# A change to a kernel

A Trainium2 kernel in Tile. Each change is traced through the code before it is run; then its result is given, and at the end why.

## The inputs

From the reference program:

~~~python
D_MODEL = 1024
BATCH = 1
SEQ = 4096
DEPTH = 1
DEC_BATCH = 8
DEC_SEQ = 1
PAST_LEN = 8192
PAGE_SIZE = 128
POOL_WINDOWS = (2, 4, 8, 16)
POOL_GROUPS = len(POOL_WINDOWS)
POOL_WIDTH = D_MODEL // 2
POOL_GROUP_DIM = POOL_WIDTH // POOL_GROUPS
POOL_STATE_ROWS = max(POOL_WINDOWS) - 1
HEAD_DIM = 64
N_Q_HEADS = (D_MODEL // 2) // HEAD_DIM
N_KV_HEADS = 2
GQA_GROUP = N_Q_HEADS // N_KV_HEADS
ATTN_WIDTH = N_Q_HEADS * HEAD_DIM
KV_WIDTH = N_KV_HEADS * HEAD_DIM
WINDOW = 128
N_BUCKETS = 32
MAX_DISTANCE = 128
RMS_EPS = 1e-6
IN_COLS = 2 * POOL_WIDTH + 2 * ATTN_WIDTH + 2 * KV_WIDTH + 2 * D_MODEL
kernel_name = "gated_pool_swa_hybrid_step"
_first_inputs = setup_inputs
_narrow_inputs = setup_inputs
_drawn_inputs = setup_inputs
def setup_inputs(seed: int = 0) -> dict:
    key = jax.random.key(seed)
    ks = jax.random.split(key, 15)
    nrm = lambda k, shape, s: jax.random.normal(k, shape, jnp.float32) * s
    return {
        "x_prompt": nrm(ks[0], (BATCH, SEQ, D_MODEL), 1.0),
        "x_sample": nrm(ks[1], (DEC_BATCH, DEC_SEQ, D_MODEL), 1.0),
        "cache_k": nrm(ks[2], (DEPTH, DEC_BATCH, WINDOW, N_KV_HEADS, HEAD_DIM), 1.0),
        "cache_v": nrm(ks[3], (DEPTH, DEC_BATCH, WINDOW, N_KV_HEADS, HEAD_DIM), 1.0),
        "state_pool": nrm(ks[4], (DEPTH, DEC_BATCH, POOL_STATE_ROWS, POOL_WIDTH), 1.0),
        "rel_bias": nrm(ks[5], (N_BUCKETS, N_Q_HEADS), 0.5),
        "g_norm": 1.0 + nrm(ks[6], (DEPTH, D_MODEL), 0.02),
        "w_in": nrm(ks[7], (DEPTH, D_MODEL, IN_COLS), D_MODEL ** -0.5),
        "pool_w_grp": nrm(ks[8], (DEPTH, POOL_GROUPS, POOL_GROUP_DIM, POOL_GROUP_DIM), POOL_GROUP_DIM ** -0.5),
        "pool_scale": 1.0 + nrm(ks[9], (DEPTH, POOL_WIDTH), 0.02),
        "attn_sinks": nrm(ks[10], (DEPTH, N_Q_HEADS), 1.0),
        "w_br_pool": nrm(ks[11], (DEPTH, POOL_WIDTH, D_MODEL), POOL_WIDTH ** -0.5),
        "w_br_attn": nrm(ks[12], (DEPTH, ATTN_WIDTH, D_MODEL), ATTN_WIDTH ** -0.5),
        "w_out": nrm(ks[13], (DEPTH, D_MODEL, D_MODEL), D_MODEL ** -0.5),
        "g_final": 1.0 + nrm(ks[14], (D_MODEL,), 0.02),
    }
def setup_inputs(seed=0):
    import zlib
    import numpy as np
    out = dict(_first_inputs(seed))
    spreads = {}
    factors = {}
    for name, (base, spread) in spreads.items():
        noise = np.random.default_rng([zlib.crc32(name.encode()), seed]).standard_normal(out[name].shape)
        drawn = base * np.exp(spread * noise) if base else spread * noise
        out[name] = jnp.asarray(drawn.astype(out[name].dtype))
    for name, factor in factors.items():
        out[name] = (out[name] * factor).astype(out[name].dtype)
    return out
def setup_inputs(seed=0):
    out = dict(_narrow_inputs(seed))
    wider = {'g_norm': 3.07, 'pool_scale': 12.0, 'attn_sinks': 12.0, 'g_final': 3.23}
    for name, times in wider.items():
        mean = out[name].mean()
        out[name] = (mean + times * (out[name] - mean)).astype(out[name].dtype)
    return out
def setup_inputs(seed=0):
    import zlib
    import numpy as np
    out = dict(_drawn_inputs(seed))
    spreads = {}
    factors = {'rel_bias': 2.903, 'attn_sinks': 2.803}
    for name, (base, spread) in spreads.items():
        noise = np.random.default_rng([zlib.crc32(name.encode()), seed]).standard_normal(out[name].shape)
        drawn = base * np.exp(spread * noise) if base else spread * noise
        out[name] = jnp.asarray(drawn.astype(out[name].dtype))
    for name, factor in factors.items():
        out[name] = (out[name] * factor).astype(out[name].dtype)
    return out
~~~

## The kernel

This version passes the check below.

~~~python
import math
from contextlib import ExitStack
import numpy as np
import concourse.bass as bass
import concourse.tile as tile
from concourse import mybir
from concourse.masks import make_identity
F32 = mybir.dt.float32
F32R = mybir.dt.float32r
AF = mybir.ActivationFunctionType
ALU = mybir.AluOpType
AX = mybir.AxisListType
PSUM = bass.MemoryType.PSUM
DRAM = bass.MemoryType.DRAM
P = 128
SEQ = 4096
D = 1024
KT = D // P
T = 512
NCH = SEQ // T
NB = T // P
NS = 8
CS = 1
TP = T + NS
NH = 8
HD = 64
WIN = (2, 4, 8, 16)
NEG = -1.0e30
EPS = 1e-6
NACT = 1
W_U, W_Z, W_Q, W_K, W_V, W_A, W_GP, W_BR, W_GA, W_O = 0, 4, 8, 12, 13, 14, 18, 26, 34, 42
FILL = [
    [("a", 0), ("a", 1)],
    [("a", 2), ("a", 3)],
    [("u", 0)],
    [("z", 0)],
    [("y", 0), ("u", 1)],
    [("z", 1)],
    [("y", 1), ("u", 2), ("z", 2)],
    [("y", 2), ("u", 3), ("z", 3)],
]
def split_kernel(ctx, tc, i, o):
    nc = tc.nc
    mm = nc.tensor.matmul
    cp = ctx.enter_context(tc.tile_pool(name="cp", bufs=1))
    sp = ctx.enter_context(tc.tile_pool(name="sp", bufs=2))
    pp = ctx.enter_context(tc.tile_pool(name="pp", bufs=1, space=PSUM))
    dp = ctx.enter_context(tc.tile_pool(name="dp", bufs=1, space=DRAM))
    cnt = [0]
    def const(shape, dt, name):
        return cp.tile(shape, dt, tag=name, name=name)
    def st(shape, tag, bufs, dt=F32, nm=None):
        cnt[0] += 1
        return sp.tile(shape, dt, tag=tag, name=f"{nm or tag}_{cnt[0]}", bufs=bufs)
    def ps_mm(w):
        cnt[0] += 1
        return pp.tile([P, w], F32, tag="mm", name=f"mm_{cnt[0]}", bufs=5)
    def ps_tp(shape):
        cnt[0] += 1
        return pp.tile(shape, F32, tag="tp", name=f"tp_{cnt[0]}", bufs=2)
    big = lambda shape, dt, nm: st(shape, "big", 8, dt, nm)
    tmp = lambda w=TP: st([P, w], "t2", 5)
    ident = const([P, P], F32, "ident")
    make_identity(nc, ident)
    ones = const([P, 1], F32, "ones")
    nc.vector.memset(ones, 1.0)
    nhalf = const([P, 8], F32, "nhalf")
    nc.scalar.mul(nhalf, ones.to_broadcast([P, 8]), -0.5)
    gn = const([P, KT], F32, "gn")
    gf = const([P, KT], F32, "gf")
    psc = const([P, 4], F32, "psc")
    cf = const([P, 4, 16], F32, "cf")
    skb = const([P, NH], F32, "skb")
    sk64 = const([64, 1], F32, "sk64")
    xs0 = const([P, KT, NS], F32, "xs0")
    def load_rest():
        nc.sync.dma_start(out=gf, in_=i["gf"])
        nc.sync.dma_start(out=psc, in_=i["psc"])
        nc.vector.tensor_scalar(out=psc, in0=psc, scalar1=0.5, scalar2=None, op0=ALU.mult)
        nc.sync.dma_start(out=cf, in_=i["cf"])
        nc.sync.dma_start(out=xs0, in_=i["xs"])
        sinks = i["sinks"]
        nc.sync.dma_start(out=skb, in_=bass.AP(tensor=sinks.tensor, offset=sinks.offset, ap=[[0, P], [1, NH]]))
        for b in range(NS):
            nc.sync.dma_start(
                out=sk64[b * NH:(b + 1) * NH, :],
                in_=bass.AP(tensor=sinks.tensor, offset=sinks.offset, ap=[[1, NH], [1, 1]]))
    wgh = const([P, 4, P], F32R, "wgh")
    wgl = const([P, 4, P], F32R, "wgl")
    xnh = const([P, KT, TP], F32R, "xnh")
    xnl = const([P, KT, TP], F32R, "xnl")
    kh2 = const([P, 2, P + T], F32R, "kh2")
    kl2 = const([P, 2, P + T], F32R, "kl2")
    vs = const([P, NB + 1, 2, P], F32R, "vs")
    carry = const([P, 4, 16], F32, "carry")
    nc.vector.memset(carry, 0.0)
    bias = const([P, NH, 2 * P], F32, "bias")
    bias64 = const([64, P], F32, "bias64")
    def wsplit(idx):
        raw = st([P, KT, P], "wr", 3)
        nc.sync.dma_start(out=raw, in_=i["wall"][idx])
        wh = st([P, KT, P], "wh", 3, F32R)
        wl = st([P, KT, P], "wl", 3, F32R)
        nc.scalar.copy(wh, raw)
        nc.vector.tensor_tensor(out=wl, in0=raw, in1=wh.bitcast(F32), op=ALU.subtract)
        return wh, wl
    def mm3(ps, wh, wl, w0, nk, rhs, start=True, stop=True):
        for k in range(nk):
            rh, rl = rhs(k)
            mm(ps, lhsT=wh[:, w0 + k, :], rhs=rh, start=start and k == 0, stop=False)
            mm(ps, lhsT=wh[:, w0 + k, :], rhs=rl, start=False, stop=False)
            mm(ps, lhsT=wl[:, w0 + k, :], rhs=rh, start=False, stop=stop and k == nk - 1)
    def lo(out, a, hi):
        nc.vector.tensor_tensor(out=out, in0=a, in1=hi.bitcast(F32), op=ALU.subtract)
    def segs(c):
        return [(0, 260), (260, TP)] if c == CS else [(0, T)]
    def project(c, wh, wl, a, b):
        ps = ps_mm(b - a)
        mm3(ps, wh, wl, 0, KT, lambda k: (xnh[:, k, a:b], xnl[:, k, a:b]))
        if c:
            return ps
        t = tmp(T)
        nc.vector.tensor_tensor(out=t, in0=ps, in1=rs0, op=ALU.mult)
        return t
    def proj(c, idx, evac):
        wh, wl = head.pop(idx, None) or wsplit(idx)
        for a, b in segs(c):
            evac(project(c, wh, wl, a, b), a, b)
    def rstd_tok(c, acc):
        rs = st([P, 8], "rs", 3)
        ssp = ps_tp([P, 8])
        for t in range(NB):
            mm(ssp[:, t:t + 1], lhsT=acc[:, t * P:(t + 1) * P], rhs=ones, start=True, stop=True)
        cols = [(P, 0, NB)]
        if c == CS:
            mm(ssp[0:NS, NB:NB + 1], lhsT=acc[:, T:TP], rhs=ones, start=True, stop=True)
            cols.append((NS, NB, NB + 1))
        for p, a, b in cols:
            nc.vector.tensor_scalar(out=rs[0:p, a:b], in0=ssp[0:p, a:b], scalar1=1.0 / D, scalar2=EPS,
                                    op0=ALU.mult, op1=ALU.add)
            nc.gpsimd.tensor_tensor(out=rs[0:p, a:b], in0=rs[0:p, a:b], in1=nhalf[0:p, a:b], op=ALU.pow)
        return rs
    def rstd_bc(c, rs, rsb=None):
        rbp = ps_tp([P, T])
        for t in range(NB):
            nc.tensor.transpose(rbp[:, t * P:(t + 1) * P], rs[:, t:t + 1].to_broadcast([P, P]), ident)
        if rsb is None:
            rsb = st([P, TP], "rsb", 1)
        nc.scalar.copy(rsb[:, 0:T], rbp)
        if c == CS:
            s3 = ps_tp([P, 8])
            nc.tensor.transpose(s3, rs[0:NS, NB:NB + 1].to_broadcast([NS, P]), ident[0:NS, 0:NS])
            nc.scalar.copy(rsb[:, T:TP], s3)
        return rsb
    state = {}
    def prep_sq(c, kk):
        if kk == 0:
            state["acc"] = st([P, TP], "acc", 1)
        acc = state["acc"]
        xt = st([P, 2, T], "xt", 2)
        nc.sync.dma_start(out=xt, in_=i["xt"][c, :, 2 * kk:2 * kk + 2, :])
        nc.scalar.activation(out=xt, in_=xt, func=AF.Square)
        if kk == 0:
            nc.gpsimd.tensor_tensor(out=acc[:, 0:T], in0=xt[:, 0, :], in1=xt[:, 1, :], op=ALU.add)
        else:
            nc.gpsimd.tensor_tensor(out=acc[:, 0:T], in0=acc[:, 0:T], in1=xt[:, 0, :], op=ALU.add)
            nc.gpsimd.tensor_tensor(out=acc[:, 0:T], in0=acc[:, 0:T], in1=xt[:, 1, :], op=ALU.add)
        if kk == 3:
            if c == CS:
                sq = st([P, KT, NS], "xsq", 1)
                nc.scalar.activation(out=sq, in_=xs0, func=AF.Square)
                nc.vector.tensor_reduce(out=acc[:, T:TP], in_=sq.rearrange("p k b -> p b k"),
                                        axis=AX.X, op=ALU.add)
    def prep_xn(c, kk):
        rsb = state["rsb"]
        xt = st([P, 2, T], "xt", 2)
        nc.sync.dma_start(out=xt, in_=i["xt"][c, :, 2 * kk:2 * kk + 2, :])
        nc.gpsimd.tensor_tensor(out=xt, in0=xt, in1=rsb[:, 0:T].unsqueeze(1).to_broadcast([P, 2, T]),
                                op=ALU.mult)
        for e in range(2):
            k = 2 * kk + e
            nc.scalar.activation(out=xnh[:, k, 0:T], in_=xt[:, e, :], func=AF.Identity, scale=gn[:, k:k + 1])
            nc.vector.scalar_tensor_tensor(out=xnl[:, k, 0:T], in0=xt[:, e, :], scalar=gn[:, k:k + 1],
                                           in1=xnh[:, k, 0:T].bitcast(F32), op0=ALU.mult, op1=ALU.subtract)
        if kk == 3 and c == CS:
            xs = st([P, KT, NS], "xsn", 1)
            nc.vector.tensor_tensor(out=xs, in0=xs0, in1=rsb[:, T:TP].unsqueeze(1).to_broadcast([P, KT, NS]),
                                    op=ALU.mult)
            nc.vector.tensor_tensor(out=xs, in0=xs, in1=gn.unsqueeze(2).to_broadcast([P, KT, NS]), op=ALU.mult)
            nc.scalar.copy(xnh[:, :, T:TP], xs)
            lo(xnl[:, :, T:TP], xs, xnh[:, :, T:TP])
    def attn_scores(c, qs, b, g):
        first = c == 0 and b == 0
        k0 = P if first else 0
        L = st([P, 4, 2 * P + 2], "L", 2)
        mx = st([P, 4], "mx", 2)
        nc.vector.tensor_copy(out=L[:, :, 2 * P], in_=skb[:, 4 * g:4 * g + 4])
        for hp in range(2):
            cnt[0] += 1
            S = pp.tile([P, 2, 2 * P], F32, tag="mm", name=f"S_{cnt[0]}", bufs=5)
            for jj in range(2):
                j = 2 * hp + jj
                lhs = qs[g][:, j, b * P:(b + 1) * P]
                mm(S[:, jj, k0:], lhsT=lhs, rhs=kh2[:, g, b * P + k0:b * P + 2 * P], start=True, stop=False)
                mm(S[:, jj, k0:], lhsT=lhs, rhs=kl2[:, g, b * P + k0:b * P + 2 * P], start=False, stop=True)
            for jj in range(2):
                j = 2 * hp + jj
                h = 4 * g + j
                nc.vector.tensor_tensor_reduce(
                    out=L[:, j, k0:2 * P], in0=S[:, jj, k0:], in1=bias[:, h, k0:], scale=1.0,
                    scalar=skb[:, h:h + 1], op0=ALU.add, op1=ALU.max, accum_out=mx[:, j:j + 1])
        nm = st([P, 4], "nm", 2)
        nc.vector.tensor_scalar(out=nm, in0=mx, scalar1=-1.0, scalar2=None, op0=ALU.mult)
        den = st([P, 4], "den", 2)
        for j in range(4):
            nc.scalar.activation(out=L[:, j, k0:2 * P + 1], in_=L[:, j, k0:2 * P + 1], func=AF.Exp,
                                 bias=nm[:, j:j + 1], accum_out=den[:, j:j + 1])
        rc = st([P, 4], "rc", 2)
        nc.vector.reciprocal(out=rc, in_=den)
        for j in range(4):
            if j < NACT:
                nc.scalar.activation(out=L[:, j, k0:2 * P], in_=L[:, j, k0:2 * P], func=AF.Identity,
                                     scale=rc[:, j:j + 1])
            else:
                nc.vector.tensor_scalar(out=L[:, j, k0:2 * P], in0=L[:, j, k0:2 * P], scalar1=rc[:, j:j + 1],
                                        scalar2=None, op0=ALU.mult)
        return L
    def attn_tr(c, b, g, L):
        kbs = [1] if c == 0 and b == 0 else [0, 1]
        pth = st([P, 2, 4, P], "pth", 2, F32R)
        ptl = st([P, 2, 4, P], "ptl", 2, F32R)
        for kb in kbs:
            tp = ps_tp([P, 4, P])
            for j in range(4):
                nc.tensor.transpose(tp[:, j, :], L[:, j, kb * P:(kb + 1) * P], ident)
            nc.scalar.copy(pth[:, kb], tp)
            lo(ptl[:, kb], tp, pth[:, kb])
        return kbs, pth, ptl
    def attn_pv(b, g, kbs, pth, ptl, ya):
        cnt[0] += 1
        pv = pp.tile([P, T], F32, tag="pv", name=f"pv_{cnt[0]}", bufs=1)
        for n, kb in enumerate(kbs):
            for m, pt in enumerate((pth, ptl)):
                mm(pv, lhsT=vs[:, b + kb, g, :], rhs=pt[:, kb].rearrange("p j q -> p (j q)"),
                   start=n == 0 and m == 0, stop=n == len(kbs) - 1 and m == 1)
        r = slice(g * HD, (g + 1) * HD)
        z = slice((1 - g) * HD, (2 - g) * HD)
        nc.scalar.copy(ya[r, 0:T], pv[z, :])
        nc.vector.tensor_tensor(out=ya[r, 0:T], in0=pv[r, :], in1=ya[r, 0:T], op=ALU.add)
    def attn_out(b, ya, sza, yah, yal):
        s = slice(b * P, (b + 1) * P)
        y3 = ya[:, 0:T].rearrange("p (j q) -> p j q", q=P)
        nc.gpsimd.tensor_tensor(out=y3, in0=y3, in1=sza[:, :, s], op=ALU.mult)
        nc.scalar.copy(yah[:, :, s], y3)
        lo(yal[:, :, s], y3, yah[:, :, s])
    def sample_attn(qb, kv, sza, yah, yal):
        kext, vext = kv[:, 0], kv[:, 1]
        qb3 = qb.rearrange("p (b r) -> p b r", r=72)
        sps = ps_tp([64, P])
        for b in range(NS):
            mm(sps, lhsT=qb[:, b * 64:b * 64 + 64], rhs=kext[:, b, :], start=b == 0, stop=b == NS - 1)
        L = st([64, P + 2], "sL", 1)
        nc.gpsimd.tensor_copy(out=L[:, P:P + 1], in_=sk64)
        mx = st([64, 1], "smx", 1)
        nc.vector.tensor_tensor_reduce(out=L[:, 0:P], in0=sps, in1=bias64, scale=1.0, scalar=sk64,
                                       op0=ALU.add, op1=ALU.max, accum_out=mx)
        nc.vector.tensor_scalar(out=mx, in0=mx, scalar1=-1.0, scalar2=None, op0=ALU.mult)
        den = st([64, 1], "sden", 1)
        nc.scalar.activation(out=L[:, 0:P + 1], in_=L[:, 0:P + 1], func=AF.Exp, bias=mx, accum_out=den)
        nc.vector.reciprocal(out=den, in_=den)
        nc.vector.tensor_scalar(out=L[:, 0:P], in0=L[:, 0:P], scalar1=den, scalar2=0.5,
                                op0=ALU.mult, op1=ALU.mult)
        ptp = ps_tp([P, 64])
        nc.tensor.transpose(ptp, L[:, 0:P], ident[0:64, 0:64])
        pts = st([P, 64], "pts", 1)
        nc.vector.tensor_copy(pts, ptp)
        vk = st([P, 2, 4, P], "xt", 2)
        for hv in range(2):
            vp = ps_tp([P, 4, P])
            for b in range(4):
                nc.tensor.transpose(vp[:, b, :], vext[:, hv * 4 + b, :], ident)
            nc.vector.tensor_copy(vk[:, hv], vp)
        op = ps_tp([P, NS, NH])
        for b in range(NS):
            mm(op[:, b, :], lhsT=vk[:, b // 4, b % 4, :], rhs=pts[:, b * NH:(b + 1) * NH], start=True, stop=True)
        ya = st([P, 4, NS], "sya", 1)
        for g in range(2):
            r = slice(g * HD, (g + 1) * HD)
            nc.vector.tensor_tensor(out=ya[r], in0=op[r, :, 4 * g:4 * g + 4].rearrange("p b j -> p j b"),
                                    in1=sza[r, :, T:TP], op=ALU.mult)
        nc.scalar.copy(yah[:, :, T:TP], ya)
        lo(yal[:, :, T:TP], ya, yah[:, :, T:TP])
    def setup_rest():
        load_rest()
        bias_band(bias_rows())
        raw = st([P, 4, P], "xt", 2)
        nc.sync.dma_start(out=raw, in_=i["wg"])
        nc.scalar.copy(wgh, raw)
        lo(wgl, raw, wgh)
    def bias_rows():
        rw = const([33, 2, NS, NH], F32R, "rw")
        rbc = rb.unsqueeze(1).to_broadcast([33, NS, NH])
        nc.vector.tensor_copy(rw[:, 0], rbc)
        nc.vector.tensor_tensor(out=rw[:, 1], in0=rbc, in1=rw[:, 0].bitcast(F32), op=ALU.subtract)
        rsk = [big([P, 4, 383], F32, f"rsk{hv}") for hv in range(2)]
        for h in range(NH):
            rp = ps_tp([P, 384])
            for e in range(2):
                mm(rp, lhsT=rw[:, e, 0, h:h + 1].to_broadcast([33, P]), rhs=ohr, start=e == 0, stop=e == 1)
            nc.scalar.copy(rsk[h // 4][:, h % 4, :], rp[:, 0:383])
        b6 = ps_tp([64, P])
        for e in range(2):
            mm(b6, lhsT=rw[:, e].rearrange("p b h -> p (b h)"), rhs=ohr[:, 128:256], start=e == 0, stop=e == 1)
        nc.vector.tensor_copy(bias64, b6)
        return rsk
    def bias_band(rsk):
        sk = dp.tile([NH, P, 383], F32, tag="sk", name="sk")
        for hv in range(2):
            nc.sync.dma_start(out=sk[hv * 4:hv * 4 + 4].rearrange("h p c -> p h c"), in_=rsk[hv])
        s = sk[0:1, 0:1, 127:128]
        nc.sync.dma_start(out=bias, in_=bass.AP(tensor=s.tensor, offset=s.offset,
                                                ap=[[382, P], [P * 383, NH], [1, 2 * P]]))
    nc.sync.dma_start(out=gn, in_=i["gn"])
    x0 = [big([P, 4, T], F32, f"x0{e}") for e in range(2)]
    head = {}
    for kk in range(4):
        if kk < 2:
            head[W_K + kk] = wsplit(W_K + kk)
        for k in (2 * kk, 2 * kk + 1):
            nc.sync.dma_start(out=x0[k // 4][:, k % 4, :], in_=i["xt"][0, :, k, :])
    for k in range(KT):
        x = x0[k // 4][:, k % 4, :]
        nc.scalar.activation(out=xnh[:, k, 0:T], in_=x, func=AF.Identity, scale=gn[:, k:k + 1])
        nc.vector.scalar_tensor_tensor(out=xnl[:, k, 0:T], in0=x, scalar=gn[:, k:k + 1],
                                       in1=xnh[:, k, 0:T].bitcast(F32), op0=ALU.mult, op1=ALU.subtract)
    rb = const([33, NH], F32, "rb")
    nc.vector.memset(rb[32:33, :], NEG)
    nc.sync.dma_start(out=rb[0:32, :], in_=i["rb"])
    oh = st([P, T], "ya", 1)
    nc.sync.dma_start(out=oh[0:33, 0:384], in_=i["oh"])
    ohr = st([33, 384], "ph", 1, F32R)
    nc.gpsimd.tensor_copy(out=ohr, in_=oh[0:33, 0:384])
    acc0 = st([P, TP], "acc", 1)
    for k in range(KT):
        sq = acc0 if k == 0 else tmp()
        nc.scalar.activation(out=sq[:, 0:T], in_=x0[k // 4][:, k % 4, :], func=AF.Square)
        if k:
            nc.vector.tensor_tensor(out=acc0[:, 0:T], in0=acc0[:, 0:T], in1=sq[:, 0:T], op=ALU.add)
    def finish(c, rs, oy, n):
        rsb = rstd_bc(c, rs)
        for e in range(KT):
            q = e // 4
            y = oy[q][:, e % 4, 0:n]
            last = c == NCH - 1
            if last and e in (1, 4):
                nc.gpsimd.tensor_tensor(out=y, in0=y, in1=rsb[:, 0:n], op=ALU.mult)
            else:
                nc.vector.scalar_tensor_tensor(out=y, in0=y, scalar=gf[:, e:e + 1], in1=rsb[:, 0:n],
                                               op0=ALU.mult, op1=ALU.mult)
            if last:
                nc.sync.dma_start(out=o["y"][c, :, e, :], in_=y)
            elif e % 2 == 1:
                nc.sync.dma_start(out=o["y"][c, :, e - 1:e + 1, :], in_=oy[q][:, e % 4 - 1:e % 4 + 1, 0:T])
            if c == CS and e % 4 == 3:
                nc.sync.dma_start(out=o["ys"][:, 4 * q:4 * q + 4, :], in_=oy[q][:, :, T:TP])
    final = None
    rs0 = rstd_bc(0, rstd_tok(0, acc0), st([P, T], "uext", 1))
    for c in range(NCH):
        smp = c == CS
        qs = [big([P, 4, TP], F32R, f"q{g}") for g in range(2)]
        if smp:
            qb = st([P, NS * 72], "t2", 5)
            nc.gpsimd.memset(qb, 0.0)
            kv = big([P, 2, NS, P], F32, "kv")
            nc.sync.dma_start(out=kv[:, 0, :, 0:P - 1], in_=i["ck"][:, :, 1:P])
            nc.sync.dma_start(out=kv[:, 1, :, 0:P - 1], in_=i["cv"][:, :, 1:P])
            uext = st([P, 4, NS, 16], "uext", 1)
            for g in range(4):
                nc.sync.dma_start(out=uext[:, g, :, 0:15], in_=i["sp"][:, g])
        def q_evac(j):
            def f(ps, a, b):
                e = min(b, T)
                n = e - a
                for g in range(2):
                    r = slice(g * HD, (g + 1) * HD)
                    z = slice((1 - g) * HD, (2 - g) * HD)
                    nc.scalar.mul(qs[g][r, j, a:e], ps[r, 0:n], 0.125)
                    nc.vector.scalar_tensor_tensor(out=qs[g][z, j, a:e], in0=ps[r, 0:n], scalar=0.125,
                                                   in1=qs[g][r, j, a:e].bitcast(F32),
                                                   op0=ALU.mult, op1=ALU.subtract)
                    if b > T:
                        nc.scalar.mul(qb.rearrange("p (b r) -> p b r", r=72)[r, :, 4 * g + j],
                                      ps[r, n:n + NS], 0.125)
            return f
        def k_evac(ps, a, b):
            e = min(b, T)
            n = e - a
            s = slice(P + a, P + e)
            for g in range(2):
                r = slice(g * HD, (g + 1) * HD)
                for z in range(2):
                    nc.scalar.copy(kh2[z * HD:(z + 1) * HD, g, s], ps[r, 0:n])
                for z in range(2):
                    lo(kl2[z * HD:(z + 1) * HD, g, s], ps[r, 0:n], kh2[r, g, s])
            if b > T:
                nc.scalar.copy(kv[:, 0, :, P - 1], ps[:, n:n + NS])
            if c == NCH - 1:
                kf = st([P, P], "kf", 1)
                nc.scalar.copy(kf, ps[:, n - P:n])
                nc.sync.dma_start(out=o["nkp"], in_=kf)
        def v_evac(vf):
            def f(ps, a, b):
                e = min(b, T)
                nc.scalar.copy(vf[:, a:e], ps[:, 0:e - a])
                if b > T:
                    nc.scalar.copy(kv[:, 1, :, P - 1], ps[:, e - a:e - a + NS])
            return f
        def za_evac(j):
            def f(ps, a, b):
                t = tmp()
                nc.scalar.activation(out=t[:, 0:b - a], in_=ps, func=AF.Tanh, scale=0.5)
                nc.vector.scalar_tensor_tensor(out=sza[:, j, a:b], in0=t[:, 0:b - a], scalar=1.0, in1=ps,
                                               op0=ALU.add, op1=ALU.mult)
            return f
        if c:
            for t_ in (kh2, kl2):
                nc.gpsimd.tensor_copy(out=t_[:, :, 0:P], in_=t_[:, :, T:T + P].bitcast(F32))
            nc.gpsimd.tensor_copy(out=vs[:, 0], in_=vs[:, NB].bitcast(F32))
        proj(c, W_K, k_evac)
        vf = tmp()
        proj(c, W_V, v_evac(vf))
        if final:
            rs = rstd_tok(final[0], final[1])
        if c == NCH - 1:
            nc.sync.dma_start(out=o["nvp"], in_=vf[:, T - P:T])
        for j in range(4):
            proj(c, W_Q + j, q_evac(j))
            if j == 0:
                vt = ps_tp([P, NB, P])
                for b in range(NB):
                    nc.tensor.transpose(vt[:, b, :], vf[:, b * P:(b + 1) * P], ident)
                for g in range(2):
                    r = slice(g * HD, (g + 1) * HD)
                    z = slice((1 - g) * HD, (2 - g) * HD)
                    nc.scalar.mul(vs[:, 1:, g, r], vt[:, :, r], 0.5)
                    nc.vector.scalar_tensor_tensor(out=vs[:, 1:, g, z], in0=vt[:, :, r], scalar=0.5,
                                                   in1=vs[:, 1:, g, r].bitcast(F32),
                                                   op0=ALU.mult, op1=ALU.subtract)
            if final and j == 2:
                finish(final[0], rs, *final[2:])
        if c == 0:
            setup_rest()
        sza = big([P, 4, TP], F32, "sza")
        if smp:
            nc.sync.dma_start(out=o["nks"], in_=kv[:, 0])
            nc.sync.dma_start(out=o["nvs"], in_=kv[:, 1])
        yah = big([P, 4, TP], F32R, "yah")
        yal = big([P, 4, TP], F32R, "yal")
        yph = big([P, 4, TP], F32R, "yph")
        ypl = big([P, 4, TP], F32R, "ypl")
        def pool_u(g):
            w = WIN[g]
            u = st([P, 16 + T], "u", 1)
            def f(ps, a, b):
                e = min(b, T)
                nc.scalar.copy(u[:, 16 + a:16 + e], ps[:, 0:e - a])
                if b > T:
                    nc.scalar.copy(uext[:, g, :, 15], ps[:, e - a:e - a + NS])
            proj(c, W_U + g, f)
            nc.gpsimd.tensor_copy(out=u[:, 0:16], in_=carry[:, g, :])
            s, d = u, 1
            while d < w:
                s2 = tmp(16 + TP)
                nc.vector.tensor_tensor(out=s2[:, 2 * d - 1:16 + T], in0=s[:, 2 * d - 1:16 + T], in1=s[:, d - 1:16 + T - d],
                                        op=ALU.add)
                s, d = s2, 2 * d
            if c == 0:
                nc.vector.tensor_tensor(out=s[:, 16:32], in0=s[:, 16:32], in1=cf[:, g, :], op=ALU.mult)
            pl = s[:, 16:16 + TP]
            nc.vector.scalar_tensor_tensor(out=pl[:, 0:T], in0=pl[:, 0:T], scalar=1.0 / w, in1=u[:, 16:],
                                           op0=ALU.mult, op1=ALU.subtract)
            nc.gpsimd.tensor_copy(out=carry[:, g, :], in_=u[:, T:T + 16])
            if c == NCH - 1:
                nc.sync.dma_start(out=o["npp"][:, g, :], in_=u[:, T + 1:T + 16])
            n = T
            if smp:
                n = TP
                nc.vector.tensor_reduce(out=pl[:, T:TP], in_=uext[:, g, :, 16 - w:16], axis=AX.X, op=ALU.add)
                nc.vector.scalar_tensor_tensor(out=pl[:, T:TP], in0=pl[:, T:TP], scalar=1.0 / w,
                                               in1=uext[:, g, :, 15], op0=ALU.mult, op1=ALU.subtract)
                nc.sync.dma_start(out=o["nps"][:, g], in_=uext[:, g, :, 1:16])
            ph = st([P, TP], "ph", 1, F32R)
            pw = st([P, TP], "pw", 1, F32R)
            nc.scalar.copy(ph[:, 0:n], pl[:, 0:n])
            lo(pw[:, 0:n], pl[:, 0:n], ph[:, 0:n])
            return ph, pw
        def pool_z(g, ph, pw):
            szp = tmp()
            def f(ps, a, b):
                t = tmp()
                nc.scalar.activation(out=t[:, 0:b - a], in_=ps, func=AF.Tanh, scale=0.5)
                nc.vector.scalar_tensor_tensor(out=szp[:, a:b], in0=t[:, 0:b - a], scalar=1.0, in1=ps,
                                               op0=ALU.add, op1=ALU.mult)
            proj(c, W_Z + g, f)
            return g, ph, pw, szp
        def pool_y(g, ph, pw, szp):
            for a, b in segs(c):
                ps = ps_mm(b - a)
                mm(ps, lhsT=wgh[:, g, :], rhs=ph[:, a:b], start=True, stop=False)
                mm(ps, lhsT=wgh[:, g, :], rhs=pw[:, a:b], start=False, stop=False)
                mm(ps, lhsT=wgl[:, g, :], rhs=ph[:, a:b], start=False, stop=True)
                nc.vector.scalar_tensor_tensor(out=szp[:, a:b], in0=ps, scalar=psc[:, g:g + 1], in1=szp[:, a:b],
                                               op0=ALU.mult, op1=ALU.mult)
                nc.scalar.copy(yph[:, g, a:b], szp[:, a:b])
                lo(ypl[:, g, a:b], szp[:, a:b], yph[:, g, a:b])
        Lq = {}
        pvt = {}
        ptq = {}
        def tr_stage(hb):
            ptq[hb] = attn_tr(c, hb // 2, hb % 2, Lq.pop(hb))
        def pv_stage(hb):
            b, g = hb // 2, hb % 2
            if g == 0:
                pvt[b] = st([P, T], "ya", 1)
            attn_pv(b, g, *ptq.pop(hb), pvt[b])
            if g == 1:
                attn_out(b, pvt[b], sza, yah, yal)
        pend = {}
        for hb in range(2 * NB):
            if hb > 0:
                tr_stage(hb - 1)
            Lq[hb] = attn_scores(c, qs, hb // 2, hb % 2)
            if hb > 1:
                pv_stage(hb - 2)
            for what, g in FILL[hb]:
                if what == "a":
                    proj(c, W_A + g, za_evac(g))
                elif what == "u":
                    pend[g] = pool_u(g)
                elif what == "z":
                    pend[g] = pool_z(g, *pend[g])
                else:
                    pool_y(*pend.pop(g))
        tr_stage(2 * NB - 1)
        mh = [None, None]
        ml = [None, None]
        w = T if not smp else TP
        gts = {}
        def gate_half(j, idx):
            wt = wsplit(idx + j)
            t = tmp()
            for a, b in segs(c):
                nc.scalar.activation(out=t[:, a:b], in_=project(c, *wt, a, b), func=AF.Tanh, scale=0.5)
            gts.setdefault(j, []).append(t)
        def branch(j):
            br = wsplit(W_BR + j)
            t1, t2 = gts.pop(j)
            for t, w0, yh, yl in ((t1, 0, yph, ypl), (t2, 4, yah, yal)):
                for a, b in segs(c):
                    ps = ps_mm(b - a)
                    mm3(ps, *br, w0, 4, lambda k: (yh[:, k, a:b], yl[:, k, a:b]))
                    nc.vector.scalar_tensor_tensor(out=t[:, a:b], in0=t[:, a:b], scalar=1.0, in1=ps,
                                                   op0=ALU.add, op1=ALU.mult)
            nc.vector.tensor_tensor(out=t1[:, 0:w], in0=t1[:, 0:w], in1=t2[:, 0:w], op=ALU.add)
            if j % 4 == 0:
                mh[j // 4] = big([P, 4, TP], F32R, f"mh{j // 4}")
                ml[j // 4] = big([P, 4, TP], F32R, f"ml{j // 4}")
            h_, l_ = mh[j // 4][:, j % 4, 0:w], ml[j // 4][:, j % 4, 0:w]
            nc.scalar.mul(h_, t1[:, 0:w], 0.5)
            nc.vector.scalar_tensor_tensor(out=l_, in0=t1[:, 0:w], scalar=0.5, in1=h_.bitcast(F32),
                                           op0=ALU.mult, op1=ALU.subtract)
        gate_half(0, W_GP)
        pool_y(*pend.pop(3))
        pv_stage(2 * NB - 2)
        gate_half(0, W_GA)
        pv_stage(2 * NB - 1)
        if smp:
            sample_attn(qb, kv, sza, yah, yal)
        for j in range(KT):
            if c + 1 < NCH and j < 4:
                prep_sq(c + 1, j)
            if c + 1 < NCH and j == 5:
                state["rs"] = rstd_tok(c + 1, state["acc"])
            if c + 1 < NCH and j == 6:
                state["rsb"] = rstd_bc(c + 1, state["rs"])
            if j + 1 < KT:
                gate_half(j + 1, W_GP)
                if j == 0:
                    gate_half(j + 1, W_GA)
                    branch(j)
                    continue
                branch(j)
                gate_half(j + 1, W_GA)
            else:
                branch(j)
        oy = [None, None]
        acc = st([P, TP], "acc", 1)
        for e in range(KT):
            if e % 4 == 0:
                oy[e // 4] = big([P, 4, TP], F32, f"oy{e // 4}")
            if e % 2 == 0:
                xt = st([P, 2, T], "xt", 2)
                nc.sync.dma_start(out=xt, in_=i["xt"][c, :, e:e + 2, :])
            wh, wl = wsplit(W_O + e)
            for a, b in segs(c):
                ps = ps_mm(b - a)
                mm3(ps, wh, wl, 0, KT, lambda k: (mh[k // 4][:, k % 4, a:b], ml[k // 4][:, k % 4, a:b]))
                f = min(b, T)
                y = oy[e // 4]
                nc.vector.tensor_tensor(out=y[:, e % 4, a:f], in0=ps[:, 0:f - a], in1=xt[:, e % 2, a:f], op=ALU.add)
                if b > T:
                    nc.vector.tensor_tensor(out=y[:, e % 4, T:TP], in0=ps[:, f - a:], in1=xs0[:, e, :], op=ALU.add)
            n = TP if smp else T
            sq = acc if e == 0 else tmp()
            nc.scalar.activation(out=sq[:, 0:n], in_=y[:, e % 4, 0:n], func=AF.Square)
            if e:
                eng = nc.vector if c == NCH - 1 and e == KT - 1 else nc.gpsimd
                if c == NCH - 1 and e in (1, 4):
                    nc.scalar.activation(out=y[:, e % 4, 0:n], in_=y[:, e % 4, 0:n], func=AF.Identity,
                                         scale=gf[:, e:e + 1])
                eng.tensor_tensor(out=acc[:, 0:n], in0=acc[:, 0:n], in1=sq[:, 0:n], op=ALU.add)
            if c + 1 < NCH and e % 2 == 1:
                prep_xn(c + 1, e // 2)
        final = (c, acc, oy, n)
    finish(final[0], rstd_tok(final[0], final[1]), *final[2:])
def _bucket(rel):
    if rel < 16:
        return rel
    return min(31, 16 + int(math.log(rel / 16) / math.log(8) * 16))
def _layout(x_prompt, x_sample, cache_k, cache_v, state_pool, rel_bias, g_norm, w_in, pool_w_grp,
            pool_scale, attn_sinks, w_br_pool, w_br_attn, w_out, g_final):
    c = lambda a: np.ascontiguousarray(a)
    w_in, wbp, wba, w_out = w_in[0], w_br_pool[0], w_br_attn[0], w_out[0]
    hd = np.arange(HD)
    perm = np.concatenate([np.concatenate([j * HD + hd, (j + 4) * HD + hd]) for j in range(4)])
    def cols(w):
        return w.reshape(KT, P, -1, P).transpose(2, 1, 0, 3)
    order = np.concatenate([np.arange(0, 1024), 1024 + perm, np.arange(1536, 1792), 1792 + perm])
    br = np.concatenate([wbp, wba[perm]], axis=0)
    wall = np.concatenate([cols(w_in[:, order]), cols(w_in[:, 2304:3328]), cols(br),
                           cols(w_in[:, 3328:4352]), cols(w_out)], axis=0)
    oh = np.zeros((33, 384), np.float32)
    cf = np.zeros((P, 4, 16), np.float32)
    for n in range(384):
        rel = 255 - n
        oh[_bucket(rel) if 0 <= rel < 128 else 32, n] = 1.0
    for g, w in enumerate(WIN):
        cf[:, g, :] = np.float32(w) / np.minimum(np.arange(16) + 1, w).astype(np.float32)
    return {
        "xt": c(x_prompt[0].reshape(NCH, T, KT, P).transpose(0, 3, 2, 1)),
        "xs": c(x_sample[:, 0].reshape(NS, KT, P).transpose(2, 1, 0)),
        "ck": c(cache_k[0].reshape(NS, P, P).transpose(2, 0, 1)),
        "cv": c(cache_v[0].reshape(NS, P, P).transpose(2, 0, 1)),
        "sp": c(state_pool[0].reshape(NS, 15, 4, P).transpose(3, 2, 0, 1)),
        "rb": c(rel_bias), "oh": oh, "cf": cf,
        "gn": c(g_norm[0].reshape(KT, P).T), "gf": c(g_final.reshape(KT, P).T),
        "psc": c(pool_scale[0].reshape(4, P).T),
        "sinks": c(attn_sinks[0]),
        "wg": c(pool_w_grp[0].transpose(1, 0, 2)),
        "wall": c(wall),
    }
_OUTS = {"y": (NCH, P, KT, T), "ys": (P, KT, NS), "nkp": (P, P), "nvp": (P, P), "npp": (P, 4, 15),
         "nks": (P, NS, P), "nvs": (P, NS, P), "nps": (P, 4, NS, 15)}
def kernel(**inputs):
    import concourse.bacc as bacc
    from concourse.bass_utils import run_bass_kernel_spmd
    arrays = _layout(**{k: np.asarray(v) for k, v in inputs.items()})
    nc = bacc.Bacc("TRN2", target_bir_lowering=False, num_devices=1, dynamic_dma_scratch_size=1024)
    i = {k: nc.dram_tensor(f"in_{k}", a.shape, F32, kind="ExternalInput").ap() for k, a in arrays.items()}
    o = {k: nc.dram_tensor(f"out_{k}", s, F32, kind="ExternalOutput").ap() for k, s in _OUTS.items()}
    with tile.TileContext(nc) as tc, ExitStack() as ctx:
        split_kernel(ctx, tc, i, o)
    r = run_bass_kernel_spmd(nc, [{f"in_{k}": a for k, a in arrays.items()}], core_ids=[0]).results[0]
    g = {k: np.asarray(r[f"out_{k}"]) for k in _OUTS}
    y = g["y"].transpose(0, 3, 2, 1).reshape(1, SEQ, D)
    ys = g["ys"].transpose(2, 1, 0).reshape(NS, 1, D)
    kp = g["nkp"].T.reshape(1, 1, P, 2, HD)
    vp = g["nvp"].T.reshape(1, 1, P, 2, HD)
    pp = g["npp"].transpose(2, 1, 0).reshape(1, 1, 15, 512)
    ks = g["nks"].transpose(1, 2, 0).reshape(1, NS, P, 2, HD)
    vs = g["nvs"].transpose(1, 2, 0).reshape(1, NS, P, 2, HD)
    sp = g["nps"].transpose(2, 3, 1, 0).reshape(1, NS, 15, 512)
    return tuple(np.ascontiguousarray(a) for a in (y, ys, kp, vp, pp, ks, vs, sp))
~~~

## The check

Each version is built for the chip and then run in the instruction-level simulator with its race detector on. The run must end, and the outputs must be finite and agree with the reference within bounds. A version can fail by a data race, a semaphore race, a deadlock, NaN or inf, wrong values, a read of memory that it has not written, or a refusal by the build. The simulator fills memory that was never written with NaN and refuses most reads of bytes that still belong to an earlier tile. Tile gives a tile its slot at its first write; tiles of one tag take their slots in the order in which the code first writes them, while other ready work may be reordered; a deadlock over slots is found when the kernel is built.

## Change 1, to the kernel above

~~~diff
--- before.py
+++ after.py
@@ -64,6 +64,8 @@
     make_identity(nc, ident)
     ones = const([P, 1], F32, "ones")
     nc.vector.memset(ones, 1.0)
+    ones2 = const([P, 2], F32R, "ones2")
+    nc.vector.tensor_copy(ones2, ones.to_broadcast([P, 2]))
     nhalf = const([P, 8], F32, "nhalf")
     nc.scalar.mul(nhalf, ones.to_broadcast([P, 8]), -0.5)
     gn = const([P, KT], F32, "gn")
@@ -128,15 +130,22 @@
             evac(project(c, wh, wl, a, b), a, b)
     def rstd_tok(c, acc):
         rs = st([P, 8], "rs", 3)
-        ssp = ps_tp([P, 8])
+        ssp = ps_tp([P, 8, 2])
+        n = TP if c == CS else T
+        ah = st([P, TP], "ph", 1, F32R)
+        al = st([P, TP], "pw", 1, F32R)
+        nc.scalar.copy(ah[:, 0:n], acc[:, 0:n])
+        lo(al[:, 0:n], acc[:, 0:n], ah[:, 0:n])
+        cols = [(P, 0, NB)]
         for t in range(NB):
-            mm(ssp[:, t:t + 1], lhsT=acc[:, t * P:(t + 1) * P], rhs=ones, start=True, stop=True)
-        cols = [(P, 0, NB)]
+            for z, ax in enumerate((ah, al)):
+                mm(ssp[:, t, :], lhsT=ax[:, t * P:(t + 1) * P], rhs=ones2, start=z == 0, stop=z == 1)
         if c == CS:
-            mm(ssp[0:NS, NB:NB + 1], lhsT=acc[:, T:TP], rhs=ones, start=True, stop=True)
+            for z, ax in enumerate((ah, al)):
+                mm(ssp[0:NS, NB, :], lhsT=ax[:, T:TP], rhs=ones2, start=z == 0, stop=z == 1)
             cols.append((NS, NB, NB + 1))
         for p, a, b in cols:
-            nc.vector.tensor_scalar(out=rs[0:p, a:b], in0=ssp[0:p, a:b], scalar1=1.0 / D, scalar2=EPS,
+            nc.vector.tensor_scalar(out=rs[0:p, a:b], in0=ssp[0:p, a:b, 0], scalar1=1.0 / D, scalar2=EPS,
                                     op0=ALU.mult, op1=ALU.add)
             nc.gpsimd.tensor_tensor(out=rs[0:p, a:b], in0=rs[0:p, a:b], in1=nhalf[0:p, a:b], op=ALU.pow)
         return rs
~~~

### Trace

1. The diff, hunk by hunk.
   - Constants: `ones2 = const([P, 2], F32R, "ones2")` in `cp`, filled by a VectorE `tensor_copy` from `ones`.
   - `ssp` goes from `[P, 8]` to `[P, 8, 2]`, tag "tp", 2 slots.
   - New `ah` takes tag "ph" and new `al` takes tag "pw", each `[P, TP]` F32R with `bufs` 1. ScalarE writes `ah`, and `lo` on VectorE writes `al`.
   - The reduction matmuls become pairs over `(ah, al)` with `rhs=ones2`, writing two columns of `ssp[:, t, :]`.
   - The sample pair writes `ssp[0:NS, NB, :]`.
   - The evacuation reads `ssp[0:p, a:b, 0]`.

2. `ones2`. `nc.vector.memset(ones, 1.0)` precedes `nc.vector.tensor_copy(ones2, ones.to_broadcast([P, 2]))`, and both columns of all 128 partitions are written before any matmul. The output is an SBUF F32R tile written by a compute engine, like `wgh`. The value 1.0 loses nothing in rounding. It adds 8 bytes per partition. This access is sound.

3. `ssp` size and zero regions. 8 × 2 fp32 is 64 bytes per partition, inside one 2 KiB bank. Each pair opens with start at z = 0 and closes at z = 1 before the next t begins. The Trainium skill's PSUM page says a `first_mm` clears the has-written bits, not the data, over the whole bank for the quadrants written. For t = 0 the pair has finished accumulating before t = 1 clears the bits, so columns 0 and 1 keep their sum. The middle trip t = 2 writes columns 4 and 5, and the last, t = 3, writes 6 and 7. The sample pair writes columns 8 and 9 on partitions 0..7 after the others are complete. No partial sum is broken.

4. Shapes of the evacuation. `ssp[0:p, a:b, 0]` with a = 0, b = 4 gives `[128, 4]` with a step of two words, matching `rs[0:p, 0:4]`. For the sample row, a = 4 and b = 5 give `[8, 1]`. It is a single PSUM input on VectorE, fp32 and aligned. Every word read is column 0 of a written pair.

5. Are `ah` and `al` fully written where read? At c = 0, n = 512, and the matmuls read columns 0..511. At c = CS, n = 520, and `ax[:, T:TP]` reads 512..519, which `acc` received from the `tensor_reduce` in `prep_sq` or, in the finish path, from the Square over `0:n`. `lo` subtracts the F32 view of `ah`. The split carries the precision of the sum. The data path is right.

6. Tag "ph": who holds its one slot when `rstd_tok` first runs? Earlier in the code stand
   `ohr = st([33, 384], "ph", 1, F32R)` and
   `nc.gpsimd.tensor_copy(out=ohr, in_=oh[0:33, 0:384])`.
   So `ohr` is the first "ph" tile written. Then comes `rs0 = rstd_bc(0, rstd_tok(0, acc0), st([P, T], "uext", 1))`, ahead of the chunk loop, which now writes `ah` as the second "ph" tile. The question is whether `ohr` has had its last read by then.

7. Readers of `ohr`. Both are in `bias_rows`: `mm(rp, ..., rhs=ohr, ...)` for eight heads and two halves, and `mm(b6, ..., rhs=ohr[:, 128:256], ...)`. `bias_rows` is reached through `setup_rest()`, called under `if c == 0:` after the four `proj(c, W_Q + j, ...)` calls. All 18 reads are therefore coded after the first `rstd_tok`. A tile's release depends on all its accessors, so `ah` cannot take the slot until those matmuls are done.

8. Can those matmuls run ahead, since other ready work may be reordered? Their inputs other than `ohr` are `rw`, made from `rb`, which needs no `rs0`. Their outputs, though, are `rp = ps_tp([P, 384])` and `b6 = ps_tp([64, P])`, tag "tp". Tiles of one tag are first written in code order. In tag "tp" that order is: `ssp` of `rstd_tok(0, acc0)`, `rbp` of `rstd_bc`, `vt` at j = 0 of the Q loop, then `rp` for h = 0..7, then `b6`. The first write of `ssp` is `mm(ssp[:, 0, :], lhsT=ah[:, 0:128], ...)`, which needs `ah`.

9. Closing the ring by hand. The first write to `ah` (`nc.scalar.copy(ah[:, 0:n], acc[:, 0:n])`) waits for the release of `ohr`. That release waits for the `rp` and `b6` matmuls. Those cannot be first written before `ssp`. `ssp` waits for `ah`. The two "tp" slots do not help, because the order within the tag, not the slot count, puts `rp` after `ssp`.

10. A second arm confirms it. `vt` reads `vf`, which `v_evac` copies from `t`, and `project` at c = 0 makes `t` by multiplying with `rs0`. `rs0` comes from the transposes of `rs`, which comes from `ssp`. `vt` precedes `rp` in tag "tp", so `rp` is behind `ah` through `rs0` as well.

11. Did the earlier version have the ring? There the matmuls read `acc0` and `ones` directly, and the second "ph" tile was `ph` in `pool_u` at c = 0, coded after `setup_rest()`. `ohr` was finished by then. The new use of "ph" alone creates the ring. Tag "pw" has no earlier holder, so `al` would get a slot at once.

12. Later calls. `rstd_tok(c + 1, ...)` at j = 5 comes after `pool_y(*pend.pop(3))`, the last reader of that chunk's `ph` and `pw`. The call on `final` inside the chunk loop comes after the V projection and before the next `pool_u`; the one after the loop has no `pool_u` behind it. None of them overlaps a live pooling tile, so only the first call is caught.

13. Weighing. The new operands, PSUM pairs and indices hold up. The slot ring of steps 7 to 9 follows from the code order on every schedule, before any value is computed. The expectation is a deadlock over slots, found when the kernel is built: `ah` waits on `ohr`, whose readers wait behind `ssp`, which waits on `ah`.

Verdict before the run: it deadlocks (chance of passing: 3 in 100).

### Result

The version deadlocked.

~~~text
DeadlockException: Deadlock detected!
Tile ph_21_166 (needed by I-168, InstTensorCopy from kernel.py::137) is waiting for a slot of tag 'ph' of pool 'sp' (bufs=1); all of that tag's slots are held by ph_10_139.
Tile acc_278_1482 (needed by I-1827, InstTensorReduce from kernel.py::181) is waiting for a slot of tag 'acc' of pool 'sp' (bufs=1); all of that tag's slots are held by acc_11_141.
Tile L_114_700 (needed by I-702, InstTensorCopy from kernel.py::206) is waiting for a slot of tag 'L' of pool 'sp' (bufs=2); all of that tag's slots are held by L_70_478, L_92_589.
Tile xt_317_1708 (needed by I-1709, InstDMACopy from kernel.py::170) is waiting for a slot of tag 'xt' of pool 'sp' (bufs=2); all of that tag's slots are held by xt_279_1483, xt_299_1596.
Tile mm_51_379 (needed by I-380, InstMatmult from kernel.py::112) is waiting for a slot of tag 'mm' of pool 'pp' (bufs=5); all of that tag's slots are held by mm_27_189, mm_30_225, mm_35_259, mm_41_305, mm_46_342.
Tile wh_100_621 (needed by I-623, InstTensorCopy from kernel.py::106) is waiting for a slot of tag 'wh' of pool 'sp' (bufs=3); all of that tag's slots are held by wh_49_375, wh_78_510, wh_84_546.
Tile wr_145_836 (needed by I-837, InstDMACopy from kernel.py::103) is waiting for a slot of tag 'wr' of pool 'sp' (bufs=3); all of that tag's slots are held by wr_105_655, wr_124_737, wr_99_619.
If the tiles on a line above must be live at the same time, raise bufs= for their tag or give some of them another tag.
  line 680, in kernel: with tile.TileContext(nc) as tc, ExitStack() as ctx:
~~~

## Trying a fix

Steps 6 to 9 found it: `ph_21_166`, wanted by I-168, is `ah`; its holder `ph_10_139` is `ohr`. A repair must separate them. Tag "u" already exists, is large enough, and has no other tile until `pool_u`, after `setup_rest()`, so `ohr` goes there.

~~~diff
--- before.py
+++ after.py
@@ -348,5 +348,5 @@
     oh = st([P, T], "ya", 1)
     nc.sync.dma_start(out=oh[0:33, 0:384], in_=i["oh"])
-    ohr = st([33, 384], "ph", 1, F32R)
+    ohr = st([33, 384], "u", 1, F32R)
     nc.gpsimd.tensor_copy(out=ohr, in_=oh[0:33, 0:384])
     acc0 = st([P, TP], "acc", 1)
~~~

`ah` becomes the first "ph" tile, so `ssp`, `rs0` and `vt` no longer wait for the bias matmuls. The first `u` is coded after those matmuls and can wait for `ohr` safely. `ohr` needs 1536 bytes per partition and the "u" slot has 2112, so no space is added; only `ones2` still adds some to a nearly full SBUF. The two-column F32R sums, unrun so far, remain the other risk. Chance of passing: 90 in 100.

The patched version passed the check.

The run confirms that the ring is gone and that the change's paired sums pass with `ohr` under "u"; the patched version was not run on a chip. The patch cures the fault for the check and keeps the whole change. It gives up some freedom: the first write of `u` in `pool_u` now waits for the last read of `ohr`. Giving `ah` the tag "u" instead is another place to mend, not run.

## Why change 1 failed

The rule is the check's own: tiles of one tag are first written in code order. A holder in a single-slot tag must therefore not have a reader behind a tile that needs the next one in that slot. Before the change `rstd_tok` took no "ph" tile, and the next one, in `pool_u`, was coded after all readers of `ohr`.

On a chip. The build stops while the instructions are being ordered, so no program exists and nothing reaches a chip.

The trace in hindsight. Steps 6 to 9 decided it and hold. The message confirms the waiting tag and its holder; the ring's "tp" arm rests on code order, since no "tp" tile is named. Step 2 counts only the 8 bytes per partition that `ones2` holds: its slot is padded to 32 bytes per partition. The patched version puts to the run what the build had cut off: the paired columns of steps 3 and 4 and the later calls of step 12 pass with `ah` and `al` still in "ph" and "pw".

To carry over. When a change gives a helper a tile from an existing single-slot tag, look at each call of the helper, the earliest first, and check that every reader of the tag's current holder is coded before it, or at least does not wait on that helper's result or on a tile ordered after it in another tag.
